# A change to a kernel

A Trainium2 kernel in raw Bass. Each change is traced through the code before it is run; then its result is given, and at the end why.

## The inputs

From the reference program:

~~~python
D_MODEL = 1024
BATCH = 1
SEQ = 256
DEPTH = 2
CTX_LEN = 256
GRID_W = 64
EPS = 1e-6
SSM_WIDTH = 512
SSM_GROUP = 16
SSM_GROUPS = SSM_WIDTH // SSM_GROUP
SSM_STATE = 64
DT_MIN = 0.001
DT_MAX = 0.1
RET_WIDTH = 512
RET_HEADS = 4
RET_HEAD_DIM = RET_WIDTH // RET_HEADS
RET_CHUNK = 128
ROPE_BASE = 10000.0
PEER_HEADS = 8
PEER_NKEYS = 128
PEER_EXPERTS = PEER_NKEYS * PEER_NKEYS
PEER_DKEY = 128
PEER_TOPK = 16
PEER_BLOCK = 128
IN_COLS = SSM_WIDTH + 4 * RET_WIDTH + 2 * D_MODEL
IN_SPLITS = (SSM_WIDTH, SSM_WIDTH + RET_WIDTH, SSM_WIDTH + 2 * RET_WIDTH,
             SSM_WIDTH + 3 * RET_WIDTH, SSM_WIDTH + 4 * RET_WIDTH,
             SSM_WIDTH + 4 * RET_WIDTH + D_MODEL)
kernel_name = "hybrid_s5_retention_peer_diffusion_trunk"
~~~

The reference program's inputs, by name, type and shape:

~~~text
x: float32 [1, 256, 1024]
c: float32 [1, 1024]
ctx: float32 [1, 256, 1024]
c_ctx: float32 [1024]
w_mod: float32 [2, 1024, 6144]
b_mod: float32 [2, 6144]
norm1_g: float32 [2, 1024]
norm2_g: float32 [2, 1024]
w_in: float32 [2, 1024, 4608]
ssm_B_re: float32 [2, 32, 64, 16]
ssm_B_im: float32 [2, 32, 64, 16]
ssm_C_re: float32 [2, 32, 16, 64]
ssm_C_im: float32 [2, 32, 16, 64]
ssm_D: float32 [2, 512]
ssm_lam_re_f: float32 [2, 32, 64]
ssm_lam_im_f: float32 [2, 32, 64]
ssm_log_dt_f: float32 [2, 32]
ssm_lam_re_b: float32 [2, 32, 64]
ssm_lam_im_b: float32 [2, 32, 64]
ssm_log_dt_b: float32 [2, 32]
w_ssm_glu: float32 [2, 512, 2048]
ret_decay_f: float32 [2, 4]
ret_decay_b: float32 [2, 4]
w_ret_up: float32 [2, 512, 1024]
w_out: float32 [2, 1024, 1024]
peer_w_q: float32 [2, 1024, 1024]
peer_sub_keys: float32 [2, 8, 2, 128, 64]
peer_u: float32 [2, 16384, 1024]
peer_v: float32 [2, 16384, 1024]
final_norm_g: float32 [1024]
~~~

## The kernel

This version passes the check below. Parts that the changes do not touch are left out, as marked.

~~~python
import math
from contextlib import ExitStack
import concourse.bass as bass
import numpy as np
from concourse import mybir
P = 128
DM = 1024
KD = DM // P
CTX, SEQ = 256, 256
TL = CTX + SEQ
DEPTH = 2
SSM = 512
NT = 16
CT = SSM // P
RH = 4
GRID_W = 64
EPS = 1e-6
NH, NK, TOPK = 8, 128, 16
# ... lines 19 to 24 left out
FRONT_UNITS = 6
# ... lines 26 to 29 left out
F32R = mybir.dt.float32r
BF16 = mybir.dt.bfloat16
I32 = mybir.dt.int32
U32 = mybir.dt.uint32
# ... lines 34 to 40 stand in the diff
C_N = 757
NG, T8 = 32, 8
NC = TL // T8
M_T, M_COS, M_SIN, M_N = 0, NC, NC + SEQ, NC + 2 * SEQ
# ... lines 45 to 56 left out
for _l in range(DEPTH):
    STAGES += [("norm1", _l, 0), ("front", _l, 0), ("s5", _l, 0), ("ret", _l, 0), ("merge", _l, 0)]
# ... lines 59 to 91 left out
BASE = first_units()
# ... lines 93 to 117 left out
class Chain:
    def __init__(self, eng, sem):
        self.eng, self.sem, self.n, self.extra = eng, sem, 0, None
    def value(self):
        return self.n if self.extra is None else self.extra + self.n
    def link(self, ins):
        self.mark(ins)
        self.eng.wait_ge(self.sem, self.value())
    def mark(self, ins):
        ins.then_inc(self.sem, 1)
        self.n += 1
# ... lines 129 to 133 left out
def build_program(nc, a, until=None):
    stages = STAGES if until is None else STAGES[:until]
    ctx = ExitStack()
    with ctx:
        def sb(name, shape, dt=F32, on=ctx):
            return on.enter_context(nc.sbuf_tensor(name, shape, dt))
        def sem(name):
            return ctx.enter_context(nc.semaphore(name))
# ... lines 142 to 151 left out
        cst = sb("cst", [P, C_N])
        par = sb("par", [P, N_N])
        s5p = sb("s5p", [P, 6, LANES])
        lg = sb("lg", [P, DEPTH * 2 * RH])
# ... lines 156 to 164 left out
        mcol = sb("mcol", [P, 48], on=mix)
# ... lines 166 to 177 left out
        kT = sb("kT", [P, RH, TL], on=mix)
# ... lines 179 to 190 left out
        qT, gT, gsT, grT = pj[:, 0:4, :], pj[:, 4:8, :], pj[:, 8:16, :], pj[:, 16:24, :]
        sub = ExitStack()
# ... lines 193 to 196 left out
        sub = ExitStack()
# ... lines 198 to 201 left out
        sub = ExitStack()
# ... lines 203 to 229 left out
        sub = ExitStack()
        decay = sb("decay", [P, RH, 2, 512], on=sub)
        dtmp = sb("dtmp", [P, RH, 512], on=sub)
# ... lines 233 to 238 stand in the diff
        mL = sb("mL", [P, KD, TL], F32R, on=sub)
        sub.close()
        sub = ExitStack()
# ... lines 242 to 315 left out
        ps = ctx.enter_context(nc.psum_tensor("ps", [P, 8, 512], F32))
# ... lines 317 to 325 left out
        dve_own, act_own = sem("dve_own"), sem("act_own")
        cond_zero, cond_ready, mod_row, mod_col, mod_done = sem("cond_zero"), sem("cond_ready"), sem("mod_row"), sem("mod_col"), sem("mod_done")
        mod_out = sem("mod_out")
# ... lines 329 to 333 left out
        u2_ps, u2_copied, s_ps, s_taken, hx_ready = (
            sem("u2_ps"), sem("u2_copied"), sem("s_ps"), sem("s_taken"), sem("hx_ready"))
# ... lines 336 to 338 left out
        proj_out = sem("proj_out")
        phase_ready, table_ready = sem("phase_ready"), sem("table_ready")
        nth_ready = sem("nth_ready")
# ... lines 342 to 349 stand in the diff
        qr_ready, score_out, score_ready = sem("qr_ready"), sem("score_out"), sem("score_ready")
        exp_in, exp_out, pick_ready, pick_ps, pick_col = (
            sem("exp_in"), sem("exp_out"), sem("pick_ready"), sem("pick_ps"), sem("pick_col"))
# ... lines 353 to 369 left out
        ident = cst[:, C_ID:C_ID + P]
        hL = pj[:, 0:KD, 0:CTX]
        iota = cst[:, C_IOTA:C_IOTA + P]
        eps = cst[:, C_EPS:C_EPS + 1]
# ... lines 374 to 383 left out
        def slot(u, k, n):
            return ring[:, u % RING, 0:k * n].rearrange("p (k n) -> p k n", n=n)
# ... lines 386 to 409 left out
        def _(sp):
            sp.dma_start(cst[:, :], a["consts"]).then_inc(const_in, 16)
            sp.dma_start(par[:, :], a["params"]).then_inc(const_in, 16)
            sp.dma_start(xT[:, :, :], a["x_t"]).then_inc(const_in, 16)
            def load(u, src, i=None, per=0):
# ... lines 415 to 421 left out
                sp.dma_start(ring[:, u % RING, 0:w], src).then_inc(unit_in[u % RING], 16)
# ... lines 423 to 430 left out
            def load_in(l, k, i=None):
                e, n = BASE[("experts", l, 0)] + k, units_before(("experts", l, 0)) + k - RING
                if i is not None:
                    sp.wait_ge(a_ready, i * RING + (n + 1))
                    src = a["experts"][l, bass.ds(i * RING + k, 1)].rearrange("o p n -> (o p) n")
                else:
# ... lines 437 to 440 left out
                    src = a["experts"][l, k]
                sp.dma_start(ring[:, e % RING, 0:DM], src[:, 0:DM]).then_inc(u_in[e % RING], 16)
            def load_out(l, k, i=None):
                e = BASE[("experts", l, 0)] + k
                sp.wait_ge(used[e % RING], e // RING if i is None else i + e // RING)
                src = a["experts"][l, k] if i is None else a["experts"][l, bass.ds(i * RING + k, 1)].rearrange("o p n -> (o p) n")
                sp.dma_start(ring[:, e % RING, DM:2 * DM], src[:, DM:2 * DM]).then_inc(unit_in[e % RING], 16)
# ... lines 448 to 462 left out
            for st in stages:
# ... lines 464 to 475 left out
                elif kind == "s5":
                    def taps(i):
# ... lines 478 to 482 left out
                        for b in range(T8):
                            src = scratch.rearrange("(j r) g x -> r g j x", j=4)[0:16, :, :, 16 * b:16 * b + P]
                            dst = mk[16 * b:16 * b + 16, :, :].rearrange("p (g j) x -> p g j x", g=2)
                            sp.dma_start(dst, src).then_inc(m_in, 16)
# ... lines 487 to 503 left out
                elif kind == "route":
# ... lines 505 to 508 left out
                    half = next_mod(st)
# ... lines 510 to 543 left out
        def _(pool):
# ... lines 545 to 548 left out
            for st in stages:
# ... lines 550 to 592 left out
                elif kind == "ret" and l == 0:
                    pool.wait_ge(proj_out, 18)
                    pool.dma_start(xT[:, :, :], a["x_t"]).then_inc(x_again, 16)
        @block.tensor
        def _(pe):
            pe.wait_ge(const_in, 48)
            def mm(out, w, x, start, stop, **k):
                return pe.matmul(out, w, x, start=start, stop=stop, **k)
# ... lines 601 to 625 left out
            for st in stages:
# ... lines 627 to 640 left out
                elif kind == "front":
                    for k in range(FRONT_UNITS):
                        f = u + front_at(l, k)
                        arrived(pe, f)
                        if k >= 2:
                            pe.wait_ge(proj_out, 18 * l + k - 1)
                        b = 2 * (k % 2)
                        high, low = front_high_at(k), elo[:, f % RING, :]
                        pe.wait_ge(fwh_ready, FRONT_UNITS * l + k + 1)
                        if k < 4:
# ... lines 651 to 656 left out
                            if k == 0:
                                for part in range(3):
                                    if part == 1:
                                        pe.wait_ge(fwl_ready, FRONT_UNITS * l + 1)
# ... lines 661 to 667 left out
                            else:
                                pe.wait_ge(fwl_ready, FRONT_UNITS * l + k + 1)
# ... lines 670 to 673 left out
                        else:
                            pe.wait_ge(fwl_ready, FRONT_UNITS * l + k + 1)
# ... lines 676 to 682 left out
                        if l == 0:
                            if k == 1:
                                pe.wait_ge(proj_out, 1)
# ... lines 686 to 689 left out
                elif kind == "s5":
                    lo, hi = layer_width(l)
                    w_ = hi - lo
                    pe.wait_ge(proj_out, 18 * l + FRONT_UNITS)
                    def chunks(i):
                        n = 4 * l + i
                        pe.wait_ge(ys_ready, max(n - 1, 0))
# ... lines 697 to 702 left out
                    def weights(i, c):
                        n = 4 * l + i
                        pe.wait_ge(q_ready, n + 1)
                        if c == 0:
                            pe.wait_ge(s_taken, n)
# ... lines 708 to 735 left out
                    def read(i):
# ... lines 737 to 739 left out
                        for g in range(4):
                            for k in range(3):
                                for h_ in range(2):
                                    q = 4 * h_ + g
                                    w_, x_ = (u2[:, 0, q, :], mk[:, q, :]) if k == 0 else (hx[:, k - 1, q, :], gk[:, k - 1, q, 0:P])
                                    last = mm(ps[HALF * h_:HALF * h_ + HALF, 6, g * P:g * P + P], w_, x_, k == 0, k == 2)
                        last.then_inc(yn_ps, 1)
                    def columns(i):
# ... lines 748 to 751 left out
                        else:
                            pe.wait_ge(ys_ready, n)
                        for t in range(T8):
                            for h_ in range(2):
                                last = mm(ps[HALF * h_:HALF * h_ + HALF, 7, NC * t:NC * t + NC], ynat[:, t, :],
                                          ident[:, NC * h_:NC * h_ + NC], True, True)
                        last.then_inc(yt_ps, 1)
                    def side(k, i):
                        v = u + 4 * i + 1 + k
                        arrived(pe, v)
                        pe.wait_ge(proj_out, 18 * l + FRONT_UNITS + 3 * i + max(k - 1, 0))
                        b = 2 * (k % 2)
                        w = slot(v, 2 * KD, P)
# ... lines 765 to 768 left out
                        for j in range(2):
                            for c in range(KD):
                                if l:
                                    last = mm(ps[:, b + j, 0:w_], w[:, j * KD + c, :], hL[:, c, :],
                                              c == 0, c == KD - 1)
                                else:
                                    high, low = side_high_at(3 * i + k), elo[:, v % RING, :]
                                    s_ = slice((j * KD + c) * P, (j * KD + c + 1) * P)
                                    mm(ps[:, b + j, :], high[:, s_], hHi[:, c, :], c == 0, False)
# ... lines 778 to 783 stand in the diff
                    pe.wait_ge(mod_out, 1)
                    taps(0)
                    weights(0, 1)
                    for i in range(S5_ITER):
                        ahead = i + 1 < S5_ITER
# ... lines 789 to 793 left out
                        if ahead:
                            chunks(i + 1)
                        if not l:
                            side(1, i)
                        if ahead:
                            arrived(pe, u + 4 * (i + 1))
# ... lines 800 to 805 stand in the diff
                        if ahead:
                            weights(i + 1, 1)
                        side(2, i)
                        if ahead and not l:
# ... lines 810 to 825 stand in the diff
                        ob = ps[:, 6 + hd % 2, :]
                        for t in range(4):
                            last = mm(ob[:, CTX:TL], vN[:, t, hd * P:(hd + 1) * P], sd[:, hd % 2, t, :], t == 0, t == 3)
                        if lo == 0:
                            for t in range(2):
                                last = mm(ob[:, 0:CTX], vN[:, t, hd * P:(hd + 1) * P], sd[:, hd % 2, 4 + t, :],
# ... lines 832 to 838 stand in the diff
                            last = mm(ps[:, b + t // 2, (t % 2) * 256:(t % 2) * 256 + 256], kT[:, hd, t * P:(t + 1) * P],
                                      qT[:, hd, CTX:TL], True, True)
                        if lo == 0:
                            for t in range(2):
                                last = mm(ps[:, b + 2, t * 256:t * 256 + 256], kT[:, hd, t * P:(t + 1) * P],
                                          qT[:, hd, 0:CTX], True, True)
# ... lines 845 to 858 stand in the diff
                    pe.wait_ge(ys_ready, 4 * (l + 1))
                    pe.wait_ge(ostd_ready, 2 * (l + 1))
                    def weights_of(n):
                        pe.wait_ge(mwl_ready, (MERGE_UNITS + OUT_UNITS) * l + n + 1)
                        return mwH[:, n % 2, :], elo[:, (u + n) % RING, :]
                    def products(j, parts):
                        high, low = weights_of(j)
                        for part in parts:
                            xL = gL if part == 2 else uL
                            for c in range(CT):
                                s_ = slice((4 * part + c) * P, (4 * part + c + 1) * P)
                                o, xh, xl = ps[:, 2 * part + j % 2, 0:w_], ugH[:, CT * (part // 2) + c, lo:hi], xL[:, c, lo:hi]
                                if j == 0 and part == 2 and c % 2 == 0:
                                    pe.wait_ge(gl_ready, 2 * l + c // 2 + 1)
                                mm(o, high[:, s_], xh, c == 0, False)
                                mm(o, low[:, s_], xh, False, False)
                                last = mm(o, high[:, s_], xl, False, c == CT - 1)
# ... lines 876 to 883 stand in the diff
                        pe.wait_ge(m_ready, KD * l + j - 1)
                        products(j, (0, 1, 2))
                    for j in range(OUT_UNITS):
# ... lines 887 to 890 left out
                        for t in range(2):
                            o = ps[:, out_bank(j) + t, 0:w_]
                            for c in range(KD):
                                s_ = slice((t * KD + c) * P, (t * KD + c + 1) * P)
                                if j + t == 0:
                                    pe.wait_ge(ml_ready, KD * l + c + 1)
                                mm(o, high[:, s_], mH[:, c, 0:w_], c == 0, False)
                                mm(o, low[:, s_], mH[:, c, 0:w_], False, False)
                                last = mm(o, high[:, s_], mL[:, c, 0:w_], False, c == KD - 1)
                        last.then_inc(used[v % RING], 1)
                elif kind == "route":
                    p = passes_before(st)
                    def queries(k, u=u, p=p, h=h):
# ... lines 904 to 906 left out
                        w = slot(u + k, 2 * KD, P)
                        for j in range(2):
                            for c in range(KD):
                                if k + j == 0:
                                    pe.wait_ge(h_ready, KD * norms_before(("norm2", l, h)) + c + 1)
                                last = mm(ps[:, k % 2, j * 256:j * 256 + 256], w[:, j * KD + c, :], h2T[:, c, :],
                                          c == 0, c == KD - 1)
                        last.then_inc(used[(u + k) % RING], 1)
                    def scores(k, p=p):
# ... lines 916 to 918 left out
                        for tb in range(2):
                            for j in range(2):
                                last = mm(ps[:, 2 + 2 * (k % 2) + tb, j * 256:j * 256 + 256],
# ... lines 922 to 934 left out
                    half = next_mod(st)
                    if half is not None:
                        pe.wait_ge(cond_ready, 2 + half)
# ... lines 938 to 972 left out
                elif kind == "experts":
# ... lines 974 to 986 left out
                    def up(k, i):
                        v = u + k
                        pe.wait_ge(ulo_ready, i * RING + (ub + k + 1))
                        hi, lo_ = ehi[:, k % 2, :], elo[:, v % RING, 0:DM]
# ... lines 991 to 997 left out
                    def down(k, i, end=False):
# ... lines 999 to 1001 left out
                        hi, lo_ = ehi[:, 2 + k % 2, :], elo[:, v % RING, DM:2 * DM]
# ... lines 1003 to 1046 left out
        def _(act):
            own = Chain(act, act_own)
# ... lines 1049 to 1056 left out
            def stddev(st, rs, w):
                n = norms_before(st)
                act.wait_ge(mean_ready, n + 1)
                act.activation(rs[:, 0:w], ps[:, mean_bank(st), 0:w], ACT.Sqrt, bias=eps).then_inc(std_ready, 1)
            def shifted(st, dst, w, lo, row):
                n = norms_before(st)
                for k in range(KD):
                    act.wait_ge(h_scaled, KD * n + k + 1)
                    for hf in range(w // 256):
# ... lines 1066 to 1068 left out
                        src = d if row else scaled(st[1], k, s)
# ... lines 1070 to 1096 left out
            for st in stages:
                kind, l, h = st
                u = BASE[st]
                if kind == "mod":
# ... lines 1101 to 1105 left out
                    act.activation(sp_(S_DT), par[:, N_LAM + 128:N_LAM + 192], ACT.Exp).then_inc(s5_lam, 1)
# ... lines 1107 to 1109 left out
                    act.activation(sp_(S_COS), sp_(S_T2), ACT.Sin, scale=-1.0,
                                   bias=cst[:, C_HPI:C_HPI + 1]).then_inc(s5_trig, 1)
# ... lines 1112 to 1129 left out
                elif kind == "front":
# ... lines 1131 to 1136 left out
                    act.activation(r8[:, :], s5p[:, S_LR, l * NG:(l + 1) * NG], ACT.Exp, scale=8.0).then_inc(pow_trig, 1)
                    for k in range(FRONT_UNITS):
                        unit_used(act, u + front_at(l, k))
                        b = 2 * (k % 2)
                        if k < 4:
                            src = ps[:, b:b + 2, :].rearrange("p b (t c) -> p (b t) c", c=256)
                            if k < 2:
                                dst = unat[:, 16 * k:16 * k + 16, :, :].rearrange("p g r c -> p r g c")
                                src = src.rearrange("p r (g c) -> p r g c", c=16)
                            else:
                                dst = vN[:, :, (k - 2) * 256:(k - 1) * 256]
                        else:
                            dst, src = kT[:, 2 * k - 8:2 * k - 6, :], ps[:, b:b + 2, :]
                        if k == 0:
                            act.activation(dst[:, 0:2, :, :], ps[:, 0:2, 0:256].rearrange("p r (g c) -> p r g c", c=16), ACT.Copy)
                            act.activation(dst[:, 2:4, :, :], ps[:, 6:8, 0:256].rearrange("p r (g c) -> p r g c", c=16), ACT.Copy
                                           ).then_inc(proj_out, 1)
                        else:
                            act.activation(dst, src, ACT.Copy).then_inc(proj_out, 1)
# ... lines 1156 to 1162 left out
                    if l == 0:
                        act.wait_ge(mod_col, 2)
                        act.activation(mcol[:, :], ps[:, 6, 2 * 2 * KD:2 * 5 * KD], ACT.Copy).then_inc(mod_out, 1)
                elif kind == "s5":
                    lo, hi = layer_width(l)
                    w_ = hi - lo
                    def tables(i):
# ... lines 1170 to 1173 left out
                        own.link(act.activation(cos, phase[:, :, 0:16], ACT.Abs))
                        act.activation(cos, cos, ACT.Sin, scale=-TWO_PI_IN,
                                       bias=cst[:, C_HPI:C_HPI + 1])
                        act.activation(tab[:, 1, :, :].rearrange("p g (a b) -> p (g a) b", b=16), phase[:, :, 0:16], ACT.Sin, scale=TWO_PI_IN
# ... lines 1178 to 1183 left out
                    def taps_out(i):
# ... lines 1185 to 1187 left out
                        src = ps[:, 6, :].rearrange("p (g x) -> p g x", g=2)[:, :, 0:240]
                        act.activation(kbar[:, :, :], src, ACT.Copy).then_inc(k_copied, 1)
# ... lines 1190 to 1202 left out
                    def columns_out(i):
                        n = 4 * l + i
                        act.wait_ge(yt_ps, n + 1)
                        act.activation(uT[:, i, :].rearrange("p (c t) -> p c t", t=T8),
                                       ps[:, 7, :].rearrange("p (t c) -> p c t", t=T8), ACT.Copy).then_inc(ys_ready, 1)
                    def side_out(k, i):
                        unit_used(act, u + 4 * i + 1 + k)
                        b = 2 * (k % 2)
                        act.activation(pj[:, 6 * i + 2 * k:6 * i + 2 * k + 2, lo:hi], ps[:, b:b + 2, 0:w_],
                                       ACT.Copy).then_inc(proj_out, 1)
                        n = 3 * i + k + 2
                        if not l and n < 12:
# ... lines 1215 to 1220 stand in the diff
                    weights_out(0, 0)
                    taps_out(0)
                    weights_out(0, 1)
# ... lines 1224 to 1227 left out
                    for i in range(S5_ITER):
                        ahead = i + 1 < S5_ITER
# ... lines 1230 to 1233 left out
                        if ahead:
# ... lines 1235 to 1238 left out
                        if ahead and not l:
                            weights_out(i + 1, 0)
                        columns_out(i)
                        if ahead and l:
                            weights_out(i + 1, 0)
# ... lines 1244 to 1262 stand in the diff
                        merge_high(l, n)
                    act.wait_ge(proj_out, 18 * (l + 1))
                    act.activation(gT[:, :, lo:hi], gT[:, :, lo:hi], ACT.Silu).then_inc(gates_on, 1)
                    def copied(hd):
                        act.wait_ge(o_ps, l * RH + hd + 1)
                        act.activation(oT[:, hd, lo:hi], ps[:, 6 + hd % 2, lo:hi], ACT.Copy).then_inc(o_copied, 1)
                    def squared(half):
                        act.wait_ge(o_copied, RH * l + 2 * half + 2)
                        s_ = slice(2 * half, 2 * half + 2)
                        act.activation(osq[:, s_, lo:hi], oT[:, s_, lo:hi], ACT.Square).then_inc(osq_ready, 1)
# ... lines 1273 to 1279 stand in the diff
                    copied(2)
                    deviation(0)
                    copied(3)
                    squared(1)
                    deviation(1)
                    def out_high(half):
                        act.wait_ge(yr_ready, 2 * l + half + 1)
# ... lines 1287 to 1294 stand in the diff
                    def m_high(j):
                        act.wait_ge(m_ready, KD * l + j + 1)
                        act.activation(mH[:, j, 0:w_], mT[:, j, 0:w_], ACT.Copy).then_inc(mh_ready, 1)
                    act.wait_ge(yr_ready, 2 * (l + 1))
# ... lines 1299 to 1309 left out
                elif kind == "route":
# ... lines 1311 to 1316 left out
                    if l == DEPTH - 1:
                        act.wait_ge(h_ready, KD * (norms_before(("norm2", l, h)) + 1))
                        act.activation(h2d[:, :, :].rearrange("p c (s t) -> p c s t", s=2),
                                       h2T[:, :, 192:256].unsqueeze(2).to_broadcast([P, KD, 2, 64]), ACT.Copy
# ... lines 1321 to 1332 left out
                    half = next_mod(st)
                    if half is not None:
# ... lines 1335 to 1342 left out
                    act.activation(best[:, :, :, :], best[:, :, :, :], ACT.Exp).then_inc(exp_out, 1)
# ... lines 1344 to 1361 left out
                elif kind == "gates":
                    gb, ng = groups_before(st), dense_tokens(l) // 4
                    _, idxT, gate, _, _, _ = peer_tiles(l)
                    def columns(n):
                        count(act, gate_ps, gb + n + 2)
                        b, m = 4 + n % 4, n // 2
                        src = ps[:, b:b + 2, :].rearrange("p b (t n) -> p n b t", n=NK)
                        if l:
                            dst = gate[:, :, 4 * n:4 * n + 8].rearrange("p n (b t) -> p n b t", b=2)
                            act.activation(dst, src, ACT.Copy).then_inc(gate_ready, 2)
# ... lines 1372 to 1390 left out
                elif kind == "experts":
# ... lines 1392 to 1407 left out
                    def gathered(n, i):
# ... lines 1409 to 1411 left out
                        act.activation(gw[:, at], ga[:, at], ACT.Copy, scale=gval[:, from_]).then_inc(gw_ready, 1)
# ... lines 1413 to 1437 left out
        def _(dve):
            own = Chain(dve, dve_own)
# ... lines 1440 to 1458 left out
            def mod_tables(l, s0, s1, src, n_done):
                dve.wait_ge(mod_col, n_done)
                b = par[:, N_BMOD + 48 * l + KD * s0:N_BMOD + 48 * l + KD * s1].unsqueeze(2).to_broadcast([P, KD * (s1 - s0), 2])
                last = v.tensor_tensor(modT[:, l, s0:s1, :, :].rearrange("p s k c -> p (s k) c"),
                                       src.rearrange("p (a c) -> p a c", c=2), b, ALU.add)
                for n in range(2):
                    if s0 <= 3 * n + 1 < s1:
                        link(last)
                        g = par[:, N_G + 16 * l + 8 * n:N_G + 16 * l + 8 * n + 8].unsqueeze(2).to_broadcast([P, 8, 2])
                        link(v.tensor_scalar(gain[:, l, n, :, :], modT[:, l, 3 * n + 1, :, :], 1.0, None, ALU.add))
                        last = v.tensor_tensor(gain[:, l, n, :, :], gain[:, l, n, :, :], g, ALU.mult)
                last.then_inc(mod_done, 1)
                dve.wait_ge(mod_done, n_done)
            def front_low(l, k):
                r = (BASE[("front", l, 0)] + front_at(l, k)) % RING
                dve.wait_ge(fwh_ready, FRONT_UNITS * l + k + 1)
# ... lines 1475 to 1483 left out
            for st in stages:
# ... lines 1485 to 1574 left out
                elif kind == "s5":
                    lo, hi = layer_width(l)
# ... lines 1577 to 1640 left out
                    def states(i):
# ... lines 1642 to 1655 left out
                        v.tensor_tensor(x[1][:, :, 1:NC], sr, sin, ALU.mult).then_inc(s_taken, 1)
                        dve.wait_ge(s_taken, n + 1)
# ... lines 1658 to 1679 left out
                    for i in range(S5_ITER):
                        ahead, early = i + 1 < S5_ITER, l > 0 and i > 0
                        if ahead and early:
# ... lines 1683 to 1688 left out
                        if ahead:
# ... lines 1690 to 1695 left out
                        if ahead:
                            skip(i + 1)
                elif kind == "ret":
                    lo, hi = layer_width(l)
                    dist = slot(u, 4, 512)
                    arrived(dve, u)
                    dve.wait_ge(ys_ready, 4 * (l + 1))
                    for hd in range(RH):
                        b = (2 * l + 1) * RH + hd
                        last = v.tensor_scalar(dtmp[:, hd, :], dist[:, 1, :], lg[:, b:b + 1], None, ALU.mult)
                    link(last)
                    for hd in range(RH):
                        f = 2 * l * RH + hd
                        last = v.scalar_tensor_tensor(decay[:, hd, 0, :], dist[:, 0, :], lg[:, f:f + 1], dtmp[:, hd, :],
                                                      ALU.mult, ALU.add)
                    last.then_inc(decay_arg, 1)
                    for j, src in enumerate((qT, kT)):
# ... lines 1713 to 1719 stand in the diff
                        dve.wait_ge(roped, 2 * l + j + 1)
                    dve.wait_ge(decay_ready, l + 1)
# ... lines 1722 to 1728 stand in the diff
                        if hd >= 2:
                            dve.wait_ge(o_ps, l * RH + hd - 1)
                        for g, (bank, which) in enumerate(((0, 1), (1, 0), (2, 0))[:3 if lo == 0 else 2]):
                            last = v.scalar_tensor_tensor(
                                sd[:, hd % 2, 2 * g:2 * g + 2, :].rearrange("p a t -> p (a t)"), ps[:, b + bank, :],
                                scale, decay[:, hd, which, :], ALU.mult, ALU.mult)
                        last.then_inc(sd_ready, 1)
                        if hd == 1:
                            dve.wait_ge(uh_ready, l + 1)
                            v.tensor_tensor(uL[:, :, lo:hi], uT[:, :, lo:hi], ugH[:, 0:CT, lo:hi].bitcast(F32), ALU.subtract
# ... lines 1739 to 1760 stand in the diff
                    def m_low(j):
                        dve.wait_ge(mh_ready, KD * l + j + 1)
                        v.tensor_tensor(mL[:, j, 0:w_], mT[:, j, 0:w_], mH[:, j, 0:w_].bitcast(F32), ALU.subtract).then_inc(ml_ready, 1)
                    dve.wait_ge(gates_on, 2 * l + 2)
                    for j in range(MERGE_UNITS):
                        dve.wait_ge(sg_ready, KD * l + j + 1)
                        unit_used(dve, u + j)
                        own.mark(v.tensor_tensor(mt1[:, j % 2, 0:w_], ps[:, j % 2, 0:w_], sgb[:, j % 2, 0:w_], ALU.mult))
                        link(v.tensor_tensor(mt2[:, j % 2, 0:w_], ps[:, 4 + j % 2, 0:w_], grT[:, j, lo:hi], ALU.mult))
                        link(v.tensor_tensor(mt1[:, j % 2, 0:w_], mt1[:, j % 2, 0:w_], gsT[:, j, lo:hi], ALU.mult))
# ... lines 1771 to 1777 left out
                    for j in range(OUT_UNITS):
# ... lines 1779 to 1781 left out
                        for t in range(2):
                            for side in range(lo // CTX, 2):
                                k = 2 * j + t
                                xs = xT[:, k, CTX * side:CTX * side + 256]
                                last = v.scalar_tensor_tensor(
                                    xs, ps[:, out_bank(j) + t, CTX * side - lo:CTX * side - lo + 256],
                                    modT[:, l, 2, k, side:side + 1], xs, ALU.mult, ALU.add)
                        last.then_inc(x_ready, 1)
                elif kind == "route":
# ... lines 1791 to 1794 left out
                    for hd in range(NH + 1):
# ... lines 1796 to 1815 left out
                        if key:
                            one, two = top[:, :, 2 * hd, :], top[:, :, 2 * hd + 1, :]
                            for r0, r1, cols, at in CAND_ROWS:
                                n_, shape = (r1 - r0) * cols, [P, 2, r1 - r0, cols]
# ... lines 1820 to 1888 left out
                    half = next_mod(st)
# ... lines 1890 to 1909 left out
                elif kind == "experts":
# ... lines 1911 to 1934 left out
                    def step(k, i, ahead, first=0):
# ... lines 1936 to 1958 left out
                        parts = ((slice(128, 192), slice(0, 64)), (slice(0, 128), slice(64, 192))) if l else (
                            (slice(0, 384), slice(0, 384)),)
# ... lines 1961 to 1963 left out
                        if ahead:
                            u_low(k + 2, i)
                    def turns(first, n):
                        with dve.Fori(0, n) as i:
                            own.loop(i, 2 * RING)
                            for k in range(RING):
                                step(k, i, True, first)
                            own.end(n)
# ... lines 1972 to 1984 left out
                    for k in range(KD):
# ... lines 1986 to 1990 left out
                        for side in range(l, 2):
                            xs = xT[:, k, CTX * side:CTX * side + 256]
                            y_ = ps[:, 4 + k // 2, (k % 2) * 256:(k % 2) * 256 + 256] if l else ps[:, k, CTX * side:CTX * side + 256]
                            last = v.scalar_tensor_tensor(xs, y_, modT[:, l, 5, k, side:side + 1], xs, ALU.mult, ALU.add)
                        last.then_inc(x_ready, 1)
def constants():
# ... lines 1997 to 2003 stand in the diff
            c[k + 32, C_PERM + k] = -1.0
        else:
            c[k - 32, C_PERM + k] = 1.0
# ... lines 2007 to 2009 left out
    for lanes, drive, out in ((slice(0, HALF), k, k + 1), (slice(HALF, P), 7 - k, 8 - k)):
# ... lines 2011 to 2015 left out
    c[:, C_EPS] = EPS
# ... lines 2017 to 2019 left out
    c[:, C_HPI] = np.float32(1.5707962)
# ... lines 2021 to 2100 left out
~~~

## The check

Each version is built for the chip and then run in the instruction-level simulator with its race detector on. The run must end, and the outputs must be finite and agree with the reference within bounds. A version can fail by a data race, a semaphore race, a deadlock, NaN or inf, wrong values, a read of memory that it has not written, or a refusal by the build. The simulator fills memory that was never written with NaN and refuses most reads of bytes that still belong to an earlier tile.

## Change 1, to the kernel above

~~~diff
--- before.py
+++ after.py
@@ -34,7 +34,7 @@
 ALU = mybir.AluOpType
 ACT = mybir.ActivationFunctionType
 AX_X = mybir.AxisListType.X
-C_ID, C_ONES_D, C_ONES_H, C_IOTA, C_PERM, C_I16, C_EPS, C_HPI = 0, 128, 256, 384, 512, 640, 656, 657
+C_ID, C_ONES_D, C_STRIP, C_IOTA, C_PERM, C_I16, C_EPS, C_HPI = 0, 128, 256, 384, 512, 640, 656, 657
 C_SEL = 658
 C_POW, C_DIAG = 660, 677
 C_PAIR = 693
@@ -233,6 +233,7 @@
         sd = sb("sd", [P, 2, 6, 256], on=sub)
         oT = sb("oT", [P, RH, TL], on=sub)
         osq = sb("osq", [P, RH, TL], on=sub)
+        orow = sb("orow", [8, 2, P], on=sub)
         mwH = sb("mwH", [P, 2, SLOT], F32R, on=sub)
         sub.close()
         sub = ExitStack()
@@ -342,8 +343,8 @@
         rope_ps, roped = sem("rope_ps"), sem("roped")
         decay_arg, decay_ready = sem("decay_arg"), sem("decay_ready")
         score_ps, sd_ready, o_ps, o_copied = sem("score_ps"), sem("sd_ready"), sem("o_ps"), sem("o_copied")
-        osq_ready, omean_ready, ostd_ready, yr_ready, ys_ready = (
-            sem("osq_ready"), sem("omean_ready"), sem("ostd_ready"), sem("yr_ready"), sem("ys_ready"))
+        osq_ready, omean_ready, ostd_ready, orstd_ready, obc_ready, yr_ready, ys_ready = (
+            sem("osq_ready"), sem("omean_ready"), sem("ostd_ready"), sem("orstd_ready"), sem("obc_ready"), sem("yr_ready"), sem("ys_ready"))
         uh_ready, ul_ready, gh_ready, gl_ready = sem("uh_ready"), sem("ul_ready"), sem("gh_ready"), sem("gl_ready")
         mwh_ready, mwl_ready, mh_ready, ml_ready = sem("mwh_ready"), sem("mwl_ready"), sem("mh_ready"), sem("ml_ready")
         gates_on, sg_ready, m_ready, x_ready = sem("gates_on"), sem("sg_ready"), sem("m_ready"), sem("x_ready")
@@ -778,6 +779,16 @@
                                     mm(ps[:, b + j, :], low[:, s_], hHi[:, c, :], False, False)
                                     last = mm(ps[:, b + j, :], high[:, s_], hLo0[:, c, :], False, c == KD - 1)
                         last.then_inc(used[v % RING], 1)
+                    def rotated():
+                        pe.wait_ge(s_taken, 4 * (l + 1))
+                        pe.wait_ge(proj_out, 18 * l + FRONT_UNITS + 2)
+                        for j, src in enumerate((qT, kT)):
+                            if j:
+                                pe.wait_ge(ys_ready, 4 * (l + 1))
+                            for hd in range(RH):
+                                last = mm(ps[:, 4 + 2 * j + hd // 2, (hd % 2) * 256:(hd % 2) * 256 + 256],
+                                          cst[:, C_PERM:C_PERM + P], src[:, hd, CTX:TL], True, True)
+                            last.then_inc(rope_ps, 1)
                     chunks(0)
                     arrived(pe, u)
                     weights(0, 0)
@@ -800,6 +811,8 @@
                         if ahead and not l:
                             weights(i + 1, 0)
                         columns(i)
+                        if not ahead:
+                            rotated()
                         if ahead and l:
                             weights(i + 1, 0)
                             taps(i + 1)
@@ -810,16 +823,10 @@
                             taps(i + 1)
                 elif kind == "ret":
                     lo = layer_width(l)[0]
-                    pe.wait_ge(proj_out, 18 * (l + 1))
-                    for j, src in enumerate((qT, kT)):
-                        for hd in range(RH):
-                            last = mm(ps[:, 2 * j + hd // 2, (hd % 2) * 256:(hd % 2) * 256 + 256],
-                                      cst[:, C_PERM:C_PERM + P], src[:, hd, CTX:TL], True, True)
-                        last.then_inc(rope_ps, 1)
+                    pe.wait_ge(proj_out, 18 * (l + 1) - 1)
                     pe.wait_ge(roped, 2 * (l + 1))
                     pe.wait_ge(ys_ready, 4 * (l + 1))
                     def outs(hd):
-                        b = 3 * (hd % 2)
                         pe.wait_ge(sd_ready, l * RH + hd + 1)
                         if hd >= 2:
                             pe.wait_ge(o_copied, l * RH + hd - 1)
@@ -832,7 +839,9 @@
                                           t == 0, t == 1)
                         last.then_inc(o_ps, 1)
                     for hd in range(RH):
-                        b = 3 * (hd % 2)
+                        b = 3 * ((hd + 1) % 2)
+                        if hd == 1:
+                            pe.wait_ge(proj_out, 18 * (l + 1))
                         if hd >= 2:
                             pe.wait_ge(sd_ready, l * RH + hd - 1)
                         for t in range(4):
@@ -845,14 +854,24 @@
                         last.then_inc(score_ps, 1)
                         if hd >= 1:
                             outs(hd - 1)
+                    blocks = (TL - lo) // P
                     def means(half):
                         pe.wait_ge(osq_ready, 2 * l + half + 1)
-                        for hd in (2 * half, 2 * half + 1):
-                            last = mm(ps[:, hd, lo:TL], cst[:, C_ONES_H:C_ONES_H + P], osq[:, hd, lo:TL], True, True)
+                        for j in range(2 * blocks):
+                            hd, t = 2 * half + j // blocks, lo + (j % blocks) * P
+                            last = mm(ps[0:8, 6 * half, 0:P], cst[:, C_STRIP + 7 - j:C_STRIP + 15 - j], osq[:, hd, t:t + P],
+                                      j == 0, j == 2 * blocks - 1)
                         last.then_inc(omean_ready, 1)
+                    def spread(half):
+                        pe.wait_ge(orstd_ready, 2 * l + half + 1)
+                        for j in range(2 * blocks):
+                            t = lo + (j % blocks) * P
+                            last = mm(ps[:, 4 + 2 * half + j // blocks, t:t + P], ident[0:8, j:j + 1].to_broadcast([8, P]),
+                                      orow[:, half, :], True, True)
+                        last.then_inc(obc_ready, 1)
                     means(0)
                     outs(RH - 1)
-                    means(1)
+                    spread(0)
                 elif kind == "merge":
                     lo, hi = layer_width(l)
                     w_ = hi - lo
@@ -876,8 +895,11 @@
                         if 2 in parts:
                             last.then_inc(used[(u + j) % RING], 1)
                     pe.wait_ge(ul_ready, l + 1)
-                    for j in range(2):
-                        products(j, (0, 1))
+                    products(0, (0,))
+                    means(1)
+                    products(0, (1,))
+                    spread(1)
+                    products(1, (0, 1))
                     for j in range(2):
                         products(j, (2,))
                     for j in range(2, MERGE_UNITS):
@@ -1215,6 +1237,15 @@
                             if n == 10:
                                 act.wait_ge(u2_ps, 4)
                             side_high(n)
+                    def decays():
+                        dist = slot(BASE[("ret", l, 0)], 4, 512)
+                        act.wait_ge(decay_arg, l + 1)
+                        act.activation(decay[:, :, 0, :], decay[:, :, 0, :], ACT.Exp)
+                        for hd in range(RH):
+                            f, b = 2 * l * RH + hd, (2 * l + 1) * RH + hd
+                            act.activation(decay[:, hd, 1, :], dist[:, 2, :], ACT.Exp, scale=lg[:, f:f + 1])
+                            last = act.activation(dtmp[:, hd, :], dist[:, 3, :], ACT.Exp, scale=lg[:, b:b + 1])
+                        last.then_inc(decay_ready, 1)
                     if l:
                         act.wait_ge(h_rebuilt, 1)
                     chunks_out(0)
@@ -1244,19 +1275,13 @@
                             taps_out(i + 1)
                         if ahead:
                             weights_out(i + 1, 1)
+                        else:
+                            decays()
                         side_out(2, i)
                         if ahead and not l:
                             taps_out(i + 1)
                 elif kind == "ret":
                     lo, hi = layer_width(l)
-                    dist = slot(u, 4, 512)
-                    act.wait_ge(decay_arg, l + 1)
-                    act.activation(decay[:, :, 0, :], decay[:, :, 0, :], ACT.Exp)
-                    for hd in range(RH):
-                        f, b = 2 * l * RH + hd, (2 * l + 1) * RH + hd
-                        act.activation(decay[:, hd, 1, :], dist[:, 2, :], ACT.Exp, scale=lg[:, f:f + 1])
-                        last = act.activation(dtmp[:, hd, :], dist[:, 3, :], ACT.Exp, scale=lg[:, b:b + 1])
-                    last.then_inc(decay_ready, 1)
                     act.wait_ge(ys_ready, 4 * (l + 1))
                     act.activation(ugH[:, 0:CT, lo:hi], uT[:, :, lo:hi], ACT.Copy).then_inc(uh_ready, 1)
                     for n in range(2):
@@ -1273,7 +1298,8 @@
                     def deviation(half):
                         act.wait_ge(omean_ready, 2 * l + half + 1)
                         s_ = slice(2 * half, 2 * half + 2)
-                        act.activation(osq[:, s_, lo:hi], ps[:, s_, lo:hi], ACT.Sqrt, bias=eps).then_inc(ostd_ready, 1)
+                        n_ = 2 * (hi - lo) // P
+                        act.activation(orow[0:n_, half, :], ps[0:n_, 6 * half, 0:P], ACT.Sqrt, bias=eps[0:n_, :]).then_inc(ostd_ready, 1)
                     copied(0)
                     copied(1)
                     squared(0)
@@ -1287,8 +1313,8 @@
                         s_ = slice(2 * half, 2 * half + 2)
                         act.activation(ugH[:, CT + 2 * half:CT + 2 * half + 2, lo:hi], gT[:, s_, lo:hi], ACT.Copy).then_inc(gh_ready, 1)
                     out_high(0)
+                    out_high(1)
                     act.activation(pj[:, 8:24, lo:hi], pj[:, 8:24, lo:hi], ACT.Sigmoid).then_inc(gates_on, 1)
-                    out_high(1)
                 elif kind == "merge":
                     lo, hi = layer_width(l)
                     w_ = hi - lo
@@ -1713,7 +1739,7 @@
                         dve.wait_ge(rope_ps, 2 * l + j + 1)
                         cos = mcst[:, M_COS:M_COS + 256].unsqueeze(1).to_broadcast([P, RH, 256])
                         sin = mcst[:, M_SIN:M_SIN + 256].unsqueeze(1).to_broadcast([P, RH, 256])
-                        pp = ps[:, 2 * j:2 * j + 2, :].rearrange("p b (a t) -> p (b a) t", a=2)
+                        pp = ps[:, 4 + 2 * j:6 + 2 * j, :].rearrange("p b (a t) -> p (b a) t", a=2)
                         own.mark(v.tensor_tensor(oT[:, :, 0:256], pp, sin, ALU.mult))
                         link(v.tensor_tensor(src[:, :, CTX:TL], src[:, :, CTX:TL], cos, ALU.mult))
                         v.tensor_tensor(src[:, :, CTX:TL], src[:, :, CTX:TL], oT[:, :, 0:256], ALU.add).then_inc(roped, 1)
@@ -1722,7 +1748,7 @@
                     v.tensor_tensor(decay[:, :, 1, :], decay[:, :, 1, :], dtmp[:, :, :], ALU.add).then_inc(used[u % RING], 1)
                     scale = P ** -0.5
                     for hd in range(RH):
-                        b = 3 * (hd % 2)
+                        b = 3 * ((hd + 1) % 2)
                         dve.wait_ge(score_ps, l * RH + hd + 1)
                         if hd == 0:
                             unit_used(dve, u)
@@ -1739,22 +1765,37 @@
                                             ).then_inc(ul_ready, 1)
                         if hd >= 2:
                             merge_low(l, hd - 2)
-                    for half in range(2):
+                    n_ = 2 * (hi - lo) // P
+                    def gated(half):
                         s_ = slice(2 * half, 2 * half + 2)
+                        dve.wait_ge(gates_on, 2 * l + 1)
+                        dve.wait_ge(o_copied, RH * l + 2 * half + 2)
+                        own.mark(v.tensor_tensor(gT[:, s_, lo:hi], oT[:, s_, lo:hi], gT[:, s_, lo:hi], ALU.mult))
+                    def inverse(half):
                         dve.wait_ge(ostd_ready, 2 * l + half + 1)
-                        dve.wait_ge(o_copied, RH * l + 2 * half + 2)
-                        link(v.reciprocal(osq[:, s_, lo:hi], osq[:, s_, lo:hi]))
-                        link(v.tensor_tensor(oT[:, s_, lo:hi], oT[:, s_, lo:hi], osq[:, s_, lo:hi], ALU.mult))
-                        dve.wait_ge(gates_on, 2 * l + 1)
-                        v.tensor_tensor(gT[:, s_, lo:hi], oT[:, s_, lo:hi], gT[:, s_, lo:hi], ALU.mult).then_inc(yr_ready, 1)
-                    if l == 0:
-                        dve.wait_ge(mod_out, 1)
-                        mod_tables(0, 2, 5, mcol[:, :], 2)
-                    for half in range(2):
+                        v.reciprocal(orow[0:n_, half, :], orow[0:n_, half, :]).then_inc(orstd_ready, 1)
+                    def normal(half):
+                        s_ = slice(2 * half, 2 * half + 2)
+                        dve.wait_ge(obc_ready, 2 * l + half + 1)
+                        dve.wait_ge(dve_own, own.value())
+                        v.tensor_tensor(gT[:, s_, lo:hi], gT[:, s_, lo:hi], ps[:, 4 + 2 * half:6 + 2 * half, lo:hi], ALU.mult
+                                        ).then_inc(yr_ready, 1)
+                    def out_low(half):
                         s_ = slice(2 * half, 2 * half + 2)
                         dve.wait_ge(gh_ready, 2 * l + half + 1)
                         v.tensor_tensor(gL[:, s_, lo:hi], gT[:, s_, lo:hi], ugH[:, CT + 2 * half:CT + 2 * half + 2, lo:hi].bitcast(F32),
                                         ALU.subtract).then_inc(gl_ready, 1)
+                    gated(0)
+                    inverse(0)
+                    normal(0)
+                    gated(1)
+                    inverse(1)
+                    out_low(0)
+                    normal(1)
+                    out_low(1)
+                    if l == 0:
+                        dve.wait_ge(mod_out, 1)
+                        mod_tables(0, 2, 5, mcol[:, :], 2)
                 elif kind == "merge":
                     lo, hi = layer_width(l)
                     w_ = hi - lo
@@ -1997,7 +2038,7 @@
     c = np.zeros((P, C_N), np.float32)
     c[:, C_ID:C_ID + P] = np.eye(P)
     c[:, C_ONES_D:C_ONES_D + P] = 1.0 / DM
-    c[:, C_ONES_H:C_ONES_H + P] = 1.0 / P
+    c[:, C_STRIP + 7] = 1.0 / P
     c[:, C_IOTA:C_IOTA + P] = np.arange(P)
     for k in range(P):
         if k % 64 < 32:
~~~

### Trace

1. The hunks in order.
- Constants: `C_ONES_H` becomes `C_STRIP`, still 256. `C_N` is unchanged.
- SBUF: `orow` [8, 2, 128], 1 KiB per partition, is added before `mwH`.
- Semaphores: `orstd_ready` and `obc_ready` are added.
- PE s5: `rotated()` runs after the last `columns(i)`, into banks 4, 5 (j=0) and 6, 7 (j=1).
- PE ret: the rope matmuls leave, the `proj_out` wait drops by one, and score banks become `3 * ((hd + 1) % 2)`.
- PE ret tail: `means` writes `ps[0:8, 6 * half, 0:P]`, `spread` writes banks 4 to 7, and `means(1)` leaves ret.
- PE merge: `products(0, (0,))`, `means(1)`, `products(0, (1,))`, `spread(1)`, then `products(1, (0, 1))`.
- ACT: `decays()` moves into s5, `deviation` writes `orow`, and `out_high(1)` goes before the Sigmoid.
- DVE: rope banks and score banks follow PE. The normalisation is split into `gated`, `inverse`, `normal` and `out_low`, with `mod_tables` after them.
- The constants function fills column `C_STRIP + 7` only.

2. Strip. Does each selector lie in its columns? For `lo` = 0, `blocks` is 4 and j runs 0 to 7. The slice `C_STRIP + 7 - j : C_STRIP + 15 - j` is 263:271 at j=0, with the 1/P column at local 0. At j=3 it is 260:268, local column 3. At j=7 it is 256:264, local column 7. Row j of the output gets block j and the other rows add zero. Start is set at j == 0 only, so the eight accumulate in one group. With `blocks` 2, j runs 0 to 3 and `n_` is 4. This closes.

3. `spread`. The stationary operand is `ident[0:8, j:j+1]` repeated over 128 columns, K=8, and the moving operand is `orow[:, half, :]`, 8 partitions. Output bank `4 + 2 * half + j // blocks`, columns `t:t + P`, matches `normal`, which reads banks `4 + 2 * half : 6 + 2 * half`. At l=1 is anything unwritten read? Rows 4 to 7 of `orow` are not rewritten for `n_` = 4. If the same bytes still hold finite layer 0 data, ident gives them zero weight. What else shares those bytes in between is in lines left out, so this remains open.

4. Early rope. `qT` is `pj` 0:4, written by `side_out(0, 0)` and `side_out(1, 0)`. These are `proj_out` 18l + 7 and 18l + 8, which is the wait `18 * l + FRONT_UNITS + 2`. `kT` comes from the front. Banks 4 and 5 wait for `s_taken` 4(l+1), and banks 6 and 7 wait for `ys_ready` 4(l+1), set by `columns_out(3)` reading bank 7. ACT reaches `columns_out(3)` with no need of `rope_ps`, so PE does not stall for ever. The other s5 users of banks 4 to 6 are partly left out.

5. Moved `decays()`. ACT waits for `decay_arg`, raised by DVE in ret after `arrived(dve, u)` and `ys_ready` 4(l+1). The last `ys_ready` is raised by ACT's `columns_out(3)`, which precedes `decays()`. DVE does not need `side_out(2, 3)` for it on the printed lines. PE's `side(2, 3)` needs `proj_out` 18l + 16, which is `side_out(0, 3)`, already issued on ACT. Does the earlier write to `decay[:, :, 1, :]` hit a live neighbour? DVE already writes the interleaved `decay[:, :, 0, :]` stripes, 2 KiB each, and `dtmp` at that time. An 8 KiB side weight overlapping the region would meet those stripes in the old order too. Smaller tiles cannot be excluded because the allocations are left out.

6. Score banks. hd=0 uses 3, 4, 5. Bank 3 was last read by `side_out(1, 3)`, number 18(l+1) - 1, which is awaited. Banks 4 and 5 are freed by `roped` 2(l+1). hd=1 uses 0, 1, 2 and waits for `proj_out` 18(l+1). hd=2 waits for `sd_ready` of hd=0, and `outs(0)` in bank 6 follows `roped`. DVE uses the same `b`. `means(0)` in bank 0 comes after hd=3's scores were issued there. Has DVE read them? `outs(3)`, which waits for the fourth `sd_ready`, comes after `means(0)`. `means(0)` waits only for `osq_ready` 2l + 1, raised by `squared(0)` from copies of heads 0 and 1. hd=3 scores use `b` = 0, so bank 0 holds scores that DVE may not have consumed.

7. Can that overwrite really occur? `osq_ready` depends on `o_copied` 2, hence on `outs(1)`, issued after the scores of hd=2. DVE's read of hd=3 needs only `score_ps` 4 and its own earlier work. Nothing printed makes `means(0)` wait for that read. The old code had `means(0)` in banks 0 and 1 while hd=3 scores were in 3, 4, 5, with hd=2 in 0 to 2. PE now writes bank 0, quadrant 0, while DVE may read it. The Trainium skill's PSUM page says a TensorE write and a VectorE read on one bank and quadrant collide and must be guarded by a semaphore. `copied(2)`, which ACT runs after `squared(0)`, cannot help, since PE waits only for `osq_ready`. This is a race that depends on timing: `squared(0)` must complete before DVE finishes hd=3.

8. Timing of step 7. PE reaches `means(0)` after `outs(2)`, which waits for `sd_ready` 3. At that moment DVE has just finished hd=2 and starts hd=3 as `score_ps` 4 is already raised. hd=3 takes three 512-element PSUM reads, bank 1 first in `g` = 0 (bank offset 0, that is bank 0), then bank 1, then bank 2. Correction: the first pair is `(0, 1)`, so bank 0 is read first. `merge_low(l, 0)` sits between hd=2 and hd=3. `outs(2)` runs six matmuls meanwhile. `means(0)` can therefore arrive before the hd=3 read of bank 0, with no order between them.

9. Semaphore chain of the second half. `deviation(1)` on ACT waits for `omean_ready` 2l + 2 and then raises `ostd_ready` to 2l + 2. That `omean_ready` comes from `means(1)`, now inside merge after `products(0, (0,))`. What does PE wait for on entering merge? The printed lines after `w_ = hi - lo` are `pe.wait_ge(ys_ready, 4 * (l + 1))` and `pe.wait_ge(ostd_ready, 2 * (l + 1))`. The hunk at 845 covers old lines 845 to 858 and the next starts at 876, so the `ostd_ready` wait at line 860 stays.

10. Values at l=0. PE runs `means(0)` so `omean_ready` is 1, ACT raises `ostd_ready` to 1, PE runs `outs(3)` and `spread(0)`, then enters merge and waits for `ostd_ready` >= 2. ACT has done `copied(3)` and `squared(1)` and waits in `deviation(1)` for `omean_ready` >= 2. Only `means(1)` raises it, and that is behind PE's wait. `ostd_ready` is raised only in `deviation`, once per half. DVE stops in `inverse(1)` on the same value. The cycle is closed on every schedule.

11. Remaining places. `gated` marks its chain and `normal` waits on `own.value()`, so the `gT` product is ordered. `out_high(1)` before the Sigmoid would need `yr_ready` 2l + 2, behind the same cycle. `mod_tables` after `out_low(1)` is never reached.

12. Weighing. The PE/ACT cycle over `ostd_ready` and `omean_ready` is certain in layer 0. The bank 0 overlap between `means(0)` and the hd=3 read comes slightly earlier but depends on whether the detector finds those two accesses unordered. It is the main rival. The forecast is a deadlock at the entry to merge, with the bank 0 race as the alternative.

Verdict before the run: it deadlocks (chance of passing: 2 in 100).

### Result

The version failed with a data race.

~~~text
PsumBankConflict: PSUM bank conflict (core 0): DVE READ(ps) and the earlier PE WRITE(ps) both use PSUM bank 0, partitions 0-31, and nothing orders them: the earlier instruction is PE instruction #1926 and engine DVE is only synchronized with PE instructions through #1916.
Prior Instruction I-4384 :  PE Matmult out=[dt.float32@ps_set:[[4096, 8], [1, 128]]] in=[dt.float32@osq_set+384:[[2048, 128], [1, 128]], dt.float32@cst_set+260:[[757, 128], [1, 8]]] start_tensor_calc=False stop_tensor_calc=False tile_size=(128, 32) tile_position=(0, 0) 
Current Instruction I-10944 : DVE TensorScalarPtr wait:S[o_ps]>=2 out=[dt.float32@sd_set+1536:[[3072, 128], [1, 512]]] in=[dt.float32@ps_set:[[4096, 128], [1, 512]], 0.08838834764831845, dt.float32@decay_set+3584:[[4096, 128], [1, 512]]] op0=AluOpType.mult reverse0=False op1=AluOpType.mult reverse1=False apply_transpose=False is_tensor_scalar_addr=False is_scalar_tensor_tensor=True is_tensor_tensor_scan=False negate_second_output=False 
~~~

## Trying a fix

Step 7 holds: DVE's read is head 3 (`decay_set+3584`, `sd_set+1536`), PE's write is `means(0)`, j=3 (`cst_set+260`, `osq_set+384`). Bank 3 is already freed by `outs(2)`. Steps 9 and 10's wait goes too, and step 3's spare `orow` rows are no longer read.

~~~diff
--- before.py
+++ after.py
@@ -860,5 +860,5 @@
                         for j in range(2 * blocks):
                             hd, t = 2 * half + j // blocks, lo + (j % blocks) * P
-                            last = mm(ps[0:8, 6 * half, 0:P], cst[:, C_STRIP + 7 - j:C_STRIP + 15 - j], osq[:, hd, t:t + P],
+                            last = mm(ps[0:8, 3 + 3 * half, 0:P], cst[:, C_STRIP + 7 - j:C_STRIP + 15 - j], osq[:, hd, t:t + P],
                                       j == 0, j == 2 * blocks - 1)
                         last.then_inc(omean_ready, 1)
@@ -867,6 +867,6 @@
                         for j in range(2 * blocks):
                             t = lo + (j % blocks) * P
-                            last = mm(ps[:, 4 + 2 * half + j // blocks, t:t + P], ident[0:8, j:j + 1].to_broadcast([8, P]),
-                                      orow[:, half, :], True, True)
+                            last = mm(ps[:, 4 + 2 * half + j // blocks, t:t + P], ident[0:2 * blocks, j:j + 1].to_broadcast([2 * blocks, P]),
+                                      orow[0:2 * blocks, half, :], True, True)
                         last.then_inc(obc_ready, 1)
                     means(0)
@@ -877,5 +877,4 @@
                     w_ = hi - lo
                     pe.wait_ge(ys_ready, 4 * (l + 1))
-                    pe.wait_ge(ostd_ready, 2 * (l + 1))
                     def weights_of(n):
                         pe.wait_ge(mwl_ready, (MERGE_UNITS + OUT_UNITS) * l + n + 1)
@@ -1300,5 +1299,5 @@
                         s_ = slice(2 * half, 2 * half + 2)
                         n_ = 2 * (hi - lo) // P
-                        act.activation(orow[0:n_, half, :], ps[0:n_, 6 * half, 0:P], ACT.Sqrt, bias=eps[0:n_, :]).then_inc(ostd_ready, 1)
+                        act.activation(orow[0:n_, half, :], ps[0:n_, 3 + 3 * half, 0:P], ACT.Sqrt, bias=eps[0:n_, :]).then_inc(ostd_ready, 1)
                     copied(0)
                     copied(1)
~~~

`outs(2)` awaits DVE's last read of bank 3, and `spread(0)` awaits, through `orstd_ready`, ACT's read of it before merge writes there. Without the `ostd_ready` wait, PE reaches `means(1)`, whose osq, bank and counts are ordered. Layer 1 reads only the four `orow` rows it writes. The remaining risk is a left-out user of a bank or of the space of `orow` or `decay`; the printed chains close, so a pass is likely. Chance of passing: 85 in 100.

The patched version passed the check.

The run confirms that the hunks together pass; the patched version was not run on a chip. The patch cures the fault: `means(0)` now follows the reads of its bank through a wait already there. It adds no wait and gives up no part of the change. Neither the removed `ostd_ready` wait nor the narrowed `orow` rows was tested alone, so the need for either is not proven by a run. The printed code shows no other place to mend.

## Why change 1 failed

The rule that decides, in the message and on the Trainium skill's PSUM page, is that accesses of two engines to one bank and quadrant must be ordered. By that page, overlap on trn2 raises `PSUM_COLLISION` and corrupts reads. Without overlap, an early `means(0)` still replaces unread scores in partitions 0 to 7.

Before the change the sums of `means(0)` went to banks 0 and 1, which held the hd=2 scores. The `sd_ready` 3 wait in `outs(2)` covered those reads, and the hd=3 scores lay in banks 3 to 5. Swapping the score banks took that cover away.

The trace in hindsight. Steps 6 to 8 found the exact pair. Step 12 went wrong in the ranking. Step 7 called the conflict "a race that depends on timing", and step 12 placed it below the certain cycle. The detector compares synchronization, not arrival times, and no wait orders these two accesses on any schedule.

Both accesses are reachable before the cycle matters. PE issues `means(0)` in ret, ahead of merge's `pe.wait_ge(ostd_ready, 2 * (l + 1))`, and the hd=3 read needs nothing from `means(1)`. Step 7 said that the read needs only `score_ps` 4 and its own earlier work, and so missed the `o_ps` wait that the message prints. That wait covers PE only through `outs(1)`, which comes before `means(0)`, so the pair stays unordered. Step 12 itself noted that the overlap comes earlier and still forecast the stall.

The cycle of steps 9 and 10 follows from the printed waits, though no run reached it. The patched version lacks it, because it deletes that `ostd_ready` wait.

Step 3 left rows 4 to 7 of `orow` open at l=1. The patched version narrows `spread` to `2 * blocks` rows. Whether those rows alone would have failed was not run.

To carry over. When a change moves tiles or results between PSUM banks, find for each later write which access last used its bank and the wait that proves that access done, also where the write itself keeps its bank. An unordered pair reached before a later deadlock should be forecast first, whatever its likely timing.
